# A change to a kernel

A Trainium2 kernel in Tile. Each change is traced through the code before it is run; then its result is given, and at the end why.

## The inputs

From the reference program:

~~~python
D_MODEL = 1024
BATCH = 1
SEQ = 256
DEPTH = 2
N_MIXERS = 2
HEAD_DIM = 64
N_HEADS = D_MODEL // HEAD_DIM
ATTN_WIDTH = N_HEADS * HEAD_DIM
ROPE_THETA = 10000.0
NORM_EPS = 1e-6
NSA_KV_HEADS = 2
NSA_GROUP = N_HEADS // NSA_KV_HEADS
NSA_KV_WIDTH = NSA_KV_HEADS * HEAD_DIM
NSA_BRANCHES = 3
CMP_LEN = 32
CMP_STRIDE = 16
CMP_HIDDEN = 256
SLC_LEN = 64
SLC_TOP = 16
WIN_LEN = 512
NSA_IN = ATTN_WIDTH + 6 * NSA_KV_WIDTH + ATTN_WIDTH + NSA_BRANCHES * N_HEADS
SLC_Q_BLOCK = 32
WIN_Q_BLOCK = 128
DIL_PATTERNS = ((128, 1), (512, 4), (2048, 16))
DIL_GROUP_HEADS = (N_HEADS - 2 * (N_HEADS // 3), N_HEADS // 3, N_HEADS // 3)
DIL_IN = 4 * ATTN_WIDTH
DIL_Q_BLOCK = 32
CHUNK = 64
Q_BLOCK = 128
NEG_INF = -1e30
LN_EPS = 1e-5
RMS_EPS = 1e-6
MLA_HEADS = 8
MLA_Q_RANK = 384
MLA_KV_RANK = 256
MLA_NOPE = 64
MLA_ROPE = 32
MLA_V = 64
SWA_HEADS = 8
SWA_KV_HEADS = 2
SWA_WINDOW = 128
SWA_LEFT_CHUNKS = SWA_WINDOW // CHUNK
FOX_HEADS = 8
CK_HEADS = 8
CK_LEFT_CHUNKS = 8
def setup_inputs(seed=0):
    out = dict(first_inputs(seed))
    for name, value in second_inputs(seed + 1).items():
        if name != "x":
            out[name + "_2"] = value
    return out
def setup_inputs(seed=0):
    import zlib
    import numpy as np
    out = dict(_drawn_inputs(seed))
    spreads = {}
    factors = {'norm_g': 4.83,
     'ada_b': 4.11,
     'nsa_pe_k': 8.0,
     'nsa_pe_v': 8.0,
     'nsa_ck_w1': 3.87,
     'nsa_ck_w2': 3.81,
     'ab_q_norm_2': 8.0,
     'ab_kv_norm_2': 8.0,
     'ab_sinks_2': 8.0,
     'cd_rel_bias_2': 7.991}
    for name, (base, spread) in spreads.items():
        noise = np.random.default_rng([zlib.crc32(name.encode()), seed]).standard_normal(out[name].shape)
        drawn = base * np.exp(spread * noise) if base else spread * noise
        out[name] = jnp.asarray(drawn.astype(out[name].dtype))
    for name, factor in factors.items():
        out[name] = (out[name] * factor).astype(out[name].dtype)
    return out
~~~

## The kernel

This version passes the check below. Parts that the changes do not touch are left out, as marked.

~~~python
from contextlib import ExitStack, nullcontext
import numpy as np
import concourse.bass as bass
import concourse.tile as tile
from concourse import mybir
from concourse._compat import with_exitstack
F32 = mybir.dt.float32
F32R = mybir.dt.float32r
BF = mybir.dt.bfloat16
AF = mybir.ActivationFunctionType
ALU = mybir.AluOpType
AX = mybir.AxisListType
PSUM = bass.MemoryType.PSUM
D = 1024
DFF = 2816
NCMP = 15
ALPHA = float(4.0 ** 0.25)
MASKED = -1e30
SINK, HEAD, ATTN = 300, 60, 1200
UNIT, RAW, NB = 1024, 5, 8
LOWS = 1
ARAW = 3
GATE = 1
PH = (((0, 0), (1, 0), (0, 1), (1, 1)), ((0, 0), (0, 1), (1, 0), (1, 1)))
USEGATE = 1
# ... lines 26 to 31 stand in the diff
ONACT = ((1, 1),)
C_TRI, C_COSQ, C_SINQ, C_COSK, C_SINK = 0, 128, 256, 384, 512
C_MCOS, C_MSIN, C_CADD, C_C01, C_BLK = 640, 704, 768, 798, 828
C_SWQ = 836
C_N = 840
def host_consts():
    f = np.float32
    ident = np.eye(128, dtype=f)
    c = np.zeros((128, C_N), f)
    i = np.arange(128)
    c[:, C_TRI:C_TRI + 128] = (i[:, None] <= i[None, :])
    t = np.arange(256, dtype=f)
    def table(half, inv):
# ... lines 45 to 51 left out
    def put(o, a):
        n = a.shape[1]
        for b in range(2):
            c[:, o + b * n:o + (b + 1) * n] = a[b * 128:(b + 1) * 128]
    put(C_COSQ, cos * f(0.125))
    put(C_SINQ, sin * f(0.125))
# ... lines 58 to 61 left out
    end = 16 * np.arange(NCMP) + 31
    ok = end[None, :] <= np.arange(256)[:, None]
    put(C_CADD, np.where(ok, f(0), f(MASKED)).astype(f))
    put(C_C01, ok.astype(f))
    for h in range(8):
        c[h * NCMP:(h + 1) * NCMP, C_BLK + h] = 1
# ... lines 68 to 82 left out
    return ident, c, m
# ... lines 84 to 86 left out
def body(ctx: ExitStack, tc: tile.TileContext, A: dict, out: bass.AP, stop=None):
    nc = tc.nc
    pe, act, dve, pool = nc.tensor, nc.scalar, nc.vector, nc.gpsimd
    cp = ctx.enter_context(tc.tile_pool(name="cp", bufs=1))
    wp = ctx.enter_context(tc.tile_pool(name="wp", bufs=1))
    ap_ = ctx.enter_context(tc.tile_pool(name="act", bufs=1))
    pp = ctx.enter_context(tc.tile_pool(name="psum", bufs=1, space=PSUM))
    count = [0]
    def nm(s):
        count[0] += 1
        return f"{s}{count[0]}"
    def first(n):
        return tc.high_priority(offset=n)
    banks, turn = {}, {}
    def assign(**kinds):
        banks.clear()
        banks.update(kinds)
    def ps(kind):
        b = banks[kind]
        i = turn.get(kind, 0)
        turn[kind] = i + 1
        return pp.tile([128, 512], F32, tag=f"b{b[i % len(b)]}", name=nm("ps"))
    ident = cp.tile([128, 128], F32, name="ident")
    nc.sync.dma_start(ident, A["k_ident"])
    x = [ap_.tile([128, D], F32, name=f"x{b}") for b in range(2)]
    for b in range(2):
        nc.sync.dma_start(x[b], A["x"][0, b * 128:(b + 1) * 128, :])
    ccol = cp.tile([128, 8], F32, name="ccol")
    nc.sync.dma_start(ccol, A["c_col"])
    gcol = cp.tile([128, 8], F32, name="gcol")
    nc.sync.dma_start(gcol, A["g_col"])
    bcol = cp.tile([128, 16], F32, name="bcol")
    nc.sync.dma_start(bcol, A["b_col"])
# ... lines 120 to 124 left out
    cc = cp.tile([128, C_N], F32, name="cc")
    mask = cp.tile([128, 1536], BF, name="mask")
    identb = cp.tile([128, 128], BF, name="identb")
    dve.tensor_copy(identb, ident)
    def wide(name):
        return ap_.tile([128, D], F32, tag="bc", bufs=5, name=nm(name))
# ... lines 131 to 148 left out
    def opened(name):
        cm = tc.tile_pool(name=name, bufs=1)
        return cm, cm.__enter__()
    def closed(cm):
        cm.__exit__(None, None, None)
    specs, made = [], []
    state = {"next": 0, "live": 0, "gate": None, "hold": False}
# ... lines 156 to 159 left out
    def spec_cols(W, nk, groups):
        for cols in groups:
            step = UNIT // sum(b - a for a, b in cols)
            for k0 in range(0, nk, step):
                spec(W, k0, min(step, nk - k0), cols)
    def raw_tile():
        return wp.tile([128, UNIT], F32, tag="wraw", bufs=RAW, name=nm("wr"))
    def make():
        W, k0, nk, cols = specs[len(made)]
# ... lines 169 to 183 left out
    def get(n):
        state["live"] += n
        state["next"] += n
        pump()
        return made[state["next"] - n:state["next"]]
    def done(n):
        state["live"] -= n
        pump()
    def mm3(p, xt, k, w, kw, c, start, stop):
        products(p, [(xt, k, w, kw)], c, start, stop)
    def products(p, terms, c, start=True, stop=True, after=None):
        n = len(terms)
        for t0 in range(0, n, LOWS):
            group = range(t0, min(t0 + LOWS, n))
            for t in group:
                xt, k, w, kw = terms[t]
                pe.matmul(p, lhsT=xt[0][:, k, :], rhs=w[0][:, kw, c], start=start and t == 0, stop=False)
                pe.matmul(p, lhsT=xt[0][:, k, :], rhs=w[1][:, kw, c], start=False, stop=False)
            for t in group:
                xt, k, w, kw = terms[t]
                pe.matmul(p, lhsT=xt[1][:, k, :], rhs=w[0][:, kw, c], start=False, stop=stop and t == n - 1)
                if after is not None:
                    after(t)
    def dense_cols(xts, nk, n, sink, kind="mm"):
        step = UNIT // n
        units = -(-nk // step)
        ws = get(units)
        for tok in range(2):
            p = ps(kind)[:, :n]
            products(p, [(xts[tok], k, ws[k // step], k % step) for k in range(nk)], slice(0, n),
                     after=lambda k: tok and (k % step == step - 1 or k == nk - 1) and done(1))
            with first(SINK):
                sink(tok, p)
    xh = ap_.tile([128, 8, 256], F32R, name="xh")
    xl = ap_.tile([128, 8, 256], F32R, name="xl")
    def xt_tiles(tok):
        return tuple(t[:, :, tok * 128:(tok + 1) * 128] for t in (xh, xl))
    def dense_T(n, sink, kind="mm"):
        ws = get(4)
        for pair in range(n // 256):
            p = ps(kind)
            for c in range(2):
                cols = slice(pair * 256 + c * 128, pair * 256 + c * 128 + 128)
                o = p[:, c * 256:(c + 1) * 256]
                for k in range(8):
# ... lines 229 to 232 left out
                    if pair == n // 256 - 1 and c and k % 2:
                        done(1)
            with first(SINK):
                sink(pair, p)
    def to_T(src, n, xt, k0):
        p = ps("pt")
        for i in range(n):
            pe.transpose(p[:, i * 128:(i + 1) * 128], src[:, i * 128:(i + 1) * 128], ident)
        v = p[:, :n * 128].rearrange("p (k t) -> p k t", k=n)
        hi, lo = (t[:, k0:k0 + n, :] for t in xt)
        end = act.activation(hi, v, AF.Copy)
        dve.tensor_sub(lo, v, hi.bitcast(F32))
        return end
    def transposes(dst, srcs, eng, width=128):
        p = ps("pt")
        for i, s in enumerate(srcs):
            pe.transpose(p[:width, i * 128:(i + 1) * 128], s, ident)
        v = p[:width, :len(srcs) * 128].rearrange("p (k t) -> p k t", k=len(srcs))
        if eng is act:
            act.activation(dst, v, AF.Copy)
        else:
            dve.tensor_copy(dst, v)
    def blocks(t, n=4):
        return [t[:, i * 128:(i + 1) * 128] for i in range(n)]
    def rstd_of(var, scale, eps):
        v = small(2)
        dve.tensor_scalar(v[:, 0:1], var, scale, eps, op0=ALU.mult, op1=ALU.add)
# ... lines 260 to 265 left out
    def half(h):
        return slice(h * 512, (h + 1) * 512)
    def deepnorm(layer, which, last=False):
        g = row("lg", A[f"ln{which}_g_2"][layer], D)
        b = row("lb", A[f"ln{which}_b_2"][layer], D)
        nxt, stats = [None, None], {}
        def sink(tok, h, p):
            xx = x[tok]
            if h == 0:
                stats[tok] = small(12)
            dve.scalar_tensor_tensor(xx[:, half(h)], xx[:, half(h)], ALPHA, p, op0=ALU.mult, op1=ALU.add)
            dve.bn_stats(stats[tok][:, h * 6:h * 6 + 6], xx[:, half(h)])
            if h == 0:
                return
            mv = small(3)
            dve.bn_aggr(mv[:, 0:2], stats[tok].rearrange("p (c s) -> p c s", c=2))
            r = rstd_of(mv[:, 1:2], 1.0, 1e-5)
            if not last:
                nxt[tok] = xt_tiles(tok)
            for i in range(2):
                c = half(i)
                dve.scalar_tensor_tensor(xx[:, c], xx[:, c], mv[:, 0:1], g[:, c], op0=ALU.subtract, op1=ALU.mult)
                dve.scalar_tensor_tensor(xx[:, c], xx[:, c], r, b[:, c], op0=ALU.mult, op1=ALU.add)
                if last:
                    nc.sync.dma_start(out[0, tok * 128:(tok + 1) * 128, c], xx[:, c])
                else:
                    end = to_T(xx[:, c], 4, nxt[tok], i * 4)
                    if i == GATE:
                        gate = end
            return None if last else gate
        return sink, nxt
    def gated(tok, h, p, g, tp):
        t = tp.tile([128, 512], F32, tag="qq", bufs=2, name=nm("yt"))
        dve.tensor_mul(t, p, g[:, half(h)])
        dve.tensor_add(x[tok][:, half(h)], x[tok][:, half(h)], t)
    def halves_sumsq(tok, h, s):
        act.activation(junk[:, half(h)], x[tok][:, half(h)], AF.Square, accum_out=s[:, h:h + 1])
# ... lines 303 to 305 left out
    def release():
        state["hold"] = False
        if not HOLD:
            state["gate"] = None
        pump()
        state["gate"] = None
    def project_out(xts, sink):
        ws = []
        for tok, h in ((0, 0), (1, 0), (0, 1), (1, 1)):
            if tok == 0:
                ws += get(4)
            p = ps("y")
            state["hold"] = tok + h == 2
            products(p, [(xts[tok], k, ws[h * 4 + k // 2], k % 2) for k in range(8)], slice(0, 512),
                     after=lambda k: tok and k % 2 and done(1))
            with first(SINK):
                end = sink(tok, h, p)
# ... lines 323 to 351 stand in the diff
        if len(dst.shape) == 4:
            c = dst.shape[2]
            t1 = t1[:, :, None, :].to_broadcast([128, H, c, 2 * hd])
            t2 = t2[:, :, None, :].to_broadcast([128, H, c, 2 * hd])
        (pool if n == 512 else dve).tensor_add(dst, t1, t2)
    BLOCKS = ((0, 128), (128, 384))
    def scores(qT, kT, masks=None):
        p = ps("s")
        for tok, (c0, c1) in enumerate(BLOCKS):
            pe.matmul(p[:, c0:c1], lhsT=qT(tok), rhs=kT[:, :c1 - c0], start=True, stop=masks is None)
            if masks is not None:
                l, r, a, b = masks(tok)
                pe.matmul(p[:, c0 + a:c0 + b], lhsT=l, rhs=r, start=False, stop=True)
        return p
    def shifted(s, added, n2, tp, scale=1.0):
        e = tp.tile([128, 384], F32, tag="e", bufs=4, name=nm("e"))
        for i, (c0, c1) in enumerate(BLOCKS):
            state["dve"] = dve.tensor_tensor_reduce(out=e[:, c0:c1], in0=s[:, c0:c1], in1=added[:, 256 - (c1 - c0):], scale=-scale,
                                     scalar=3e38, op0=ALU.add, op1=ALU.min, accum_out=n2[:, i:i + 1])
        return e
    def exps(e, n2, den):
        for i, (c0, c1) in enumerate(BLOCKS):
            act.activation(e[:, c0:c1], e[:, c0:c1], AF.Exp, bias=n2[:, i:i + 1], scale=-1.0, accum_out=den[:, i:i + 1])
        return e
    def av(e, v, o, c0, start, eng, tp, stop=True):
        p = ps("pt")
        for i in range(3):
            pe.transpose(p[:, i * 128:(i + 1) * 128], e[:, i * 128:(i + 1) * 128], ident)
        t = tp.tile([128, 384], F32, tag="eT", bufs=3, name=nm("eT"))
        if eng is act:
            act.activation(t, p[:, :384], AF.Copy)
        else:
            dve.tensor_copy(t, p[:, :384])
        pe.matmul(o[0][:, c0:c0 + 64], lhsT=t[:, 0:128], rhs=v(0), start=start, stop=stop)
        pe.matmul(o[1][:, c0:c0 + 64], lhsT=t[:, 128:256], rhs=v(0), start=start, stop=False)
        pe.matmul(o[1][:, c0:c0 + 64], lhsT=t[:, 256:384], rhs=v(1), start=False, stop=stop)
    windows = [mask[:, i * 256:(i + 1) * 256] for i in range(3)]
    alibi, causal, chunks = (mask[:, a:a + 256] for a in (768, 1024, 1280))
    def chunk_masks(tok):
        return identb, mask[:, 1472:1536], tok * 128 + 64, tok * 128 + 128
    def by_head(t):
        return t.rearrange("p (h d) -> p h d", h=8)
    def close_heads(o, den, oxt, k0, tp):
        rd = tp.tile([128, 8, 2], F32, tag="rd", bufs=2, name=nm("rd"))
        dve.reciprocal(rd, den)
        for tok in range(2):
            t = tp.tile([128, 512], F32, tag="mix", bufs=2, name=nm("mix"))
# ... lines 399 to 405 stand in the diff
        for k0 in order:
            for cols in out_groups:
                for k in range(2):
                    spec(W, k0 + 2 * k, 2, cols[0:1])
    w_nsa, w_dil = A["nsa_w_in"][0], A["dil_w_in"][0]
    w_ab, w_cd = A["ab_w_in_2"][0], A["cd_w_in_2"][0]
    out_groups = [[(0, 512)], [(512, 1024)]]
# ... lines 413 to 423 stand in the diff
    spec_cols(A["ab_w_uq_2"][0], 3, [[(0, 384)], [(384, 768)]])
    spec_cols(A["ab_w_ukv_2"][0], 2, [[(0, 512)], [(512, 1024)]])
    spec_halves(A["ab_w_out_2"][0], (4, 0))
    ffn_groups = [(0, 256)] + [(a, a + 512) for a in range(256, DFF, 512)]
    def spec_ffn(layer):
        wg, wu, wd = A["ffn_w_gate_2"][layer], A["ffn_w_up_2"][layer], A["ffn_w_down_2"][layer]
        def down(g):
            for k in range(ffn_groups[g][0] // 128, ffn_groups[g][1] // 128):
                spec(wd, k, 1, [(0, D)])
        for g, cols in enumerate(ffn_groups):
            spec_cols(wg, 8, [[cols]])
            spec_cols(wu, 8, [[cols]])
# ... lines 436 to 439 left out
    spec_cols(w_cd, 8, [[(0, 512)], [(512, 1024)], [(1024, 1280)], [(1280, 1544)],
                        [(1544, 2056)], [(2056, 2568)], [(2568, 3080)]])
    spec_halves(A["cd_w_out_2"][0], (0, 4))
    spec_ffn(1)
    hc = cp.tile([128, 8], F32, name="hc")
    cs = cp.tile([128, 8], F32, name="cs")
    act.activation(hc, ccol, AF.Tanh, scale=0.5)
    dve.scalar_tensor_tensor(hc, hc, 1.0, ccol, op0=ALU.add, op1=ALU.mult)
    dve.tensor_scalar(cs, hc, 0.5, None, op0=ALU.mult)
    dve.tensor_scalar(bcol[:, 8:16], bcol[:, 8:16], 1.0, None, op0=ALU.add)
    arow = {}
    def ada_rows(rows, new, ahead):
        items = [(r, h, u) for r in rows for h in range(2) for u in range(4)]
        raws, at = [], {"i": 0}
        def load():
            if len(raws) < len(items):
                (name, layer, col), h, u = items[len(raws)]
                raws.append(new().rearrange("p (k n) -> p k n", k=2))
                nc.sync.dma_start(raws[-1], A["ada_w"][layer, u * 256:(u + 1) * 256, col + h * 512:col + h * 512 + 512]
                                  .rearrange("(k p) n -> p k n", p=128))
        def step(after=None):
# ... lines 461 to 465 left out
            if h == 0 and u == 0:
                arow[name] = wide("arow")
                at["b"] = row("ab", A["ada_b"][layer, col:col + D], D)
                at["g"] = row("g1", A["norm_g"][layer], D) if name == "scale" else None
            if u == 0:
                at["ac"] = wp.tile([128, 512], F32, tag="aacc", bufs=2, name=nm("ac"))
            ac, raw = at["ac"], raws[i]
            with behind(after):
                for j in range(2):
                    k = u * 2 + j
                    if k == 0:
                        dve.tensor_scalar(ac, raw[:, j, :], cs[:, k:k + 1], None, op0=ALU.mult)
                    else:
                        dve.scalar_tensor_tensor(ac, raw[:, j, :], cs[:, k:k + 1], ac, op0=ALU.mult, op1=ALU.add)
# ... lines 480 to 482 left out
            p = ps("pt")
            pe.matmul(p, lhsT=ones, rhs=ac, start=True, stop=True)
            dst, br = arow[name][:, half(h)], at["b"][:, half(h)]
            if at["g"] is None:
                dve.tensor_add(dst, p, br)
            else:
                dve.scalar_tensor_tensor(dst, p, 1.0, br, op0=ALU.add, op1=ALU.add)
                dve.tensor_mul(dst, dst, at["g"][:, half(h)])
        for _ in range(ahead):
            load()
        return step
    assign(mm=[0, 1, 2, 3, 4, 5], pt=[6, 7])
    cmN, np_ = opened("nsa")
    xt = [xt_tiles(0), xt_tiles(1)]
    kT = np_.tile([128, 4, 256], F32, name="kT")
    vS = np_.tile([128, 2, 128], F32, name="vS")
    vW = np_.tile([128, 2, 128], F32, name="vW")
    gates = np_.tile([128, 2, 48], F32, name="gates")
    peT = np_.tile([128, 2, 16], F32, name="peT")
    w2k = np_.tile([128, 2, 128], F32, name="w2k")
    w2v = np_.tile([128, 2, 64], F32, name="w2v")
# ... lines 504 to 510 stand in the diff
    xnT = a0.tile([128, 8, 256], F32, name="xnT")
    for tok in range(2):
        r = rms_rstd(x[tok], D)
        xn = wide("xn")
        act.activation(xn, x[tok], AF.Copy, scale=r)
        for h in range(2):
            transposes(xnT[:, h * 4:h * 4 + 4, tok * 128:(tok + 1) * 128], blocks(xn[:, half(h)]), act if h else dve)
    accp = [ps("mm") for _ in range(6)]
    raws = {}
    def load(k):
        raws[k] = []
        for u in range(2):
            raw = raw_tile().rearrange("p (k n) -> p k n", k=4)
            for j in range(2):
                nc.sync.dma_start(raw[:, :, j * 128:(j + 1) * 128],
                                  A["ada_w"][0, u * 512:(u + 1) * 512, j * D + k * 128:j * D + (k + 1) * 128]
# ... lines 527 to 530 left out
    def modulate(k):
        r = raws[k]
        ac = [a0.tile([128, 256], F32, tag="aacc", bufs=4, name=nm("ac")) for _ in range(2)]
        for i in range(2):
            if i < HACT:
                act.activation(ac[i], r[i], AF.Copy, scale=cs[:, i:i + 1])
            else:
                dve.tensor_scalar(ac[i], r[i], cs[:, i:i + 1], None, op0=ALU.mult)
        for j in range(2, 8):
            dve.scalar_tensor_tensor(ac[j % 2], r[j], cs[:, j:j + 1], ac[j % 2], op0=ALU.mult, op1=ALU.add)
        p = ps("pt")
        for i in range(2):
            c = slice(i * 128, (i + 1) * 128)
# ... lines 544 to 548 left out
        hk = a0.tile([128, 256], F32, tag="hk", bufs=2, name=nm("hk"))
        act.activation(hk, xnT[:, k, :], AF.Identity, scale=ab[:, 1:2], bias=ab[:, 0:1])
        for tok in range(2):
            c = slice(tok * 128, (tok + 1) * 128)
            act.activation(xt[tok][0][:, k, :], hk[:, c], AF.Copy)
            dve.tensor_sub(xt[tok][1][:, k, :], hk[:, c], xt[tok][0][:, k, :].bitcast(F32))
    def multiply(k):
        state["next"] += 2
        w = made[state["next"] - 2:state["next"]]
        for gi, (i, c) in enumerate(((0, slice(0, 384)), (0, slice(384, 816)), (1, slice(0, 512)))):
            for tok in range(2):
                mm3(accp[gi * 2 + tok][:, :c.stop - c.start], xt[tok], k, w[i], 0, c, k == 0, k == 7)
    load(0)
    for k in range(8):
        if k < 7:
            load(k + 1)
        with first(HEAD):
# ... lines 566 to 568 left out
    with behind(state["dma"] if CONSTS < 2 else None):
        nc.sync.dma_start(cc, A["k_cc"])
    pump()
    with behind(state["dma"] if CONSTS == 0 else None):
        load_masks()
        nc.sync.dma_start(peT, A["pe_T"])
        for j in range(2):
            nc.sync.dma_start(w2k[:, :, j * 64:(j + 1) * 64], A["nsa_ck_w2"][0].rearrange("(k p) n -> p k n", p=128))
        nc.sync.dma_start(w2v, A["nsa_cv_w2"][0].rearrange("(k p) n -> p k n", p=128))
    multiply(7)
    closed(cmA)
    cmB, pB = opened("nsaB")
    blk = [(pB.tile([128, 16, 30], F32R, name=f"blkh{m}"), pB.tile([128, 16, 30], F32R, name=f"blkl{m}")) for m in range(2)]
    cmK, pK = opened("nsaK")
    kvT = pK.tile([128, 4, 256], F32, name="kvT")
    with first(ATTN):
        pool.tensor_copy(cmask, cc[:, C_CADD:C_CADD + 2 * NCMP].rearrange("p (t n) -> p t n", t=2))
        for tok in range(2):
            dup = pK.tile([128, 4, 2, 64], F32, tag="kvd", bufs=2, name=nm("kvd"))
            act.activation(dup, accp[tok][:, :256].rearrange("p (a d) -> p a d", a=4)[:, :, None, :].to_broadcast([128, 4, 2, 64]), AF.Copy)
            p = ps("pt")
            for i in range(4):
                pe.transpose(p[:, i * 128:(i + 1) * 128], dup[:, i].rearrange("p a d -> p (a d)"), ident)
            v = p.rearrange("p (k t) -> p k t", k=4)
            dve.tensor_copy(kvT[0:64, :, tok * 128:(tok + 1) * 128], v[0:64])
            act.activation(kvT[64:128, :, max(tok * 128 - 1, 0):tok * 128 + 127], v[64:128, :, 1 - tok:], AF.Copy)
        for m in range(2):
            f = pK.tile([128, 16, 30], F32, tag="blk", bufs=2, name=nm("blk"))
            hi, lo = blk[m]
            for g in range(2):
                src = kvT[:, 2 * m + g, 0:1]
                src = bass.AP(tensor=src.tensor, offset=src.offset, ap=[list(src.ap[0]), [2, 16], [16, NCMP]])
                dve.tensor_add(f[:, :, g * NCMP:(g + 1) * NCMP], src, peT[:, m, :, None].to_broadcast([128, 16, NCMP]))
            act.activation(hi, f, AF.Copy)
            dve.tensor_sub(lo, f, hi.bitcast(F32))
    closed(cmK)
    cmQ, pQ = opened("nsaQ")
    def k_side(p, tok, a, b, i):
        r = pQ.tile([128, 2, 2, 64], F32, tag="kd", bufs=2, name=nm("kd"))
        rope(r, p[:, a:b].rearrange("p (g d) -> p g d", g=2), 2, 32, tab(C_COSK, tok, 64), tab(C_SINK, tok, 64), pQ)
        transposes(kT[:, 2 * i:2 * i + 2, tok * 128:(tok + 1) * 128],
                   [r[:, g].rearrange("p a d -> p (a d)") for g in range(2)], act)
    def q_side(tok, g, p):
# ... lines 612 to 618 stand in the diff
        for tok in range(2):
            q_side(tok, 1, accp[4 + tok])
        for tok in range(2):
            k_side(accp[tok], tok, 256, 384, 0)
            p = accp[2 + tok]
            act.activation(vS[:, tok, :], p[:, 0:128], AF.Copy)
            k_side(p, tok, 128, 256, 1)
# ... lines 626 to 634 stand in the diff
            w, l = ws[j // 4], blk[m]
            for i, (a, b) in enumerate(((0, 0), (0, 1), (1, 0))):
# ... lines 637 to 671 stand in the diff
            c = slice(pr * 30, (pr + 1) * 30)
# ... lines 673 to 679 stand in the diff
        act.activation(s, s, AF.Exp)
        if tok == 0:
            dve.tensor_mul(s, s, tab(C_C01, tok, NCMP)[:, None, :].to_broadcast([128, 8, NCMP]))
        dve.tensor_reduce(d8, s, axis=AX.X, op=ALU.add)
        if tok == 0:
            dve.tensor_scalar(d8, d8, 1.0, None, op0=ALU.max)
        dve.reciprocal(d8, d8)
        dve.tensor_mul(d8, d8, gates[:, tok, :].rearrange("p (h b) -> p h b", b=3)[:, g * 8:(g + 1) * 8, 0])
        dve.tensor_mul(s, s, d8[:, :, None].to_broadcast([128, 8, NCMP]))
        pT = ps("pt")
        pe.transpose(pT[:120, :128], s.rearrange("p h n -> p (h n)"), ident)
        t = pC.tile([128, 128], F32, tag="cT", bufs=4, name=nm("cT"))
# ... lines 692 to 698 stand in the diff
        es = []
        for br in range(2):
            s = scores(lambda tok: qr[tok][g][hs, hh // 2, :], kT[hs, 2 * br + g, :])
            n2 = small(2)
            es.append(exps(shifted(s, causal, n2, pC), n2, den[:, 2 * br:2 * br + 2]))
        dve.reciprocal(rd, den)
        h = g * 8 + hh
        dve.tensor_mul(rd.rearrange("p (b t) -> p b t", b=2), rd.rearrange("p (b t) -> p b t", b=2),
                       gates[:, :, h * 3 + 1:h * 3 + 3].rearrange("p t b -> p b t"))
        for br in range(2):
            e, vv = es[br], (vS, vW)[br]
            for i, (c0, c1) in enumerate(BLOCKS):
                r = rd[:, 2 * br + i:2 * br + i + 1]
                if (br, i) in ONACT:
# ... lines 713 to 748 stand in the diff
    def nsa_out(tok, h, p):
        gated(tok, h, p, arow["gate0"], pC)
        halves_sumsq(tok, h, ssq[tok])
        if h:
            s = small(1)
            dve.tensor_add(s, ssq[tok][:, 0:1], ssq[tok][:, 1:2])
            r = rstd_of(s, 1.0 / D, 1e-6)
            xt[tok] = xt_tiles(tok)
            for i in range(2):
                t = pC.tile([128, 512], F32, tag="qq", bufs=2, name=nm("yt"))
                dve.scalar_tensor_tensor(t, x[tok][:, half(i)], r, arow["scale"][:, half(i)], op0=ALU.mult, op1=ALU.mult)
                dve.tensor_add(t, t, arow["shift"][:, half(i)])
                end = to_T(t, 4, xt[tok], i * 4)
# ... lines 762 to 768 stand in the diff
        return finish()
    assign(mm=[0, 1], s=[2, 3], pt=[4, 5], o=[6, 7])
    with tc.tile_pool(name="dil", bufs=1) as dp:
        qT = dp.tile([128, 8, 256], F32, name="qT")
        kT = dp.tile([128, 8, 256], F32, name="kT")
        v = dp.tile([128, 2, D], F32, name="v")
        zs = [dp.tile([128, D], F32, name=f"dz{t}") for t in range(2)]
        oz = [dp.tile([128, D], F32, name=f"do{t}") for t in range(2)]
        nmx = dp.tile([128, 16, 2], F32, name="nmx")
        den = dp.tile([128, 16, 2], F32, name="den")
        ada = ada_rows((("gate1", 1, 2 * D),), lambda: wide("ar"), 2)
        def qk_sink(dst, i, cosn, sinn, eng):
            def sink(tok, p):
                qq = dp.tile([128, 512], F32, tag="qq", bufs=2, name=nm("qq"))
                rope(by_head(qq), by_head(p), 8, 32, tab(cosn, tok, 64), tab(sinn, tok, 64), dp)
                transposes(dst[:, i * 4:i * 4 + 4, tok * 128:(tok + 1) * 128], blocks(qq), eng)
            return sink
        def v_sink(i):
            return lambda tok, p: act.activation(v[:, tok, half(i)], p, AF.Copy)
        def z_sink(i):
            return lambda tok, p: silu2(p, zs[tok][:, half(i)], dp)
        def dil_heads(g):
            o = [ps("o"), ps("o")]
            for hh in range(8):
                h = g * 8 + hh
                hs = slice((h % 2) * 64, (h % 2) * 64 + 64)
# ... lines 795 to 797 left out
                av(e, lambda b: v[:, b, h * 64:(h + 1) * 64], o, hh * 64, True, (act, dve)[hh % 2], dp)
                ada(state["dve"] if PACE else None)
            rd = dp.tile([128, 8, 2], F32, tag="rd", bufs=2, name=nm("rd"))
            dve.reciprocal(rd, den[:, g * 8:(g + 1) * 8, :])
            for tok in range(2):
                dve.tensor_mul(by_head(oz[tok][:, half(g)]), by_head(o[tok]), rd[:, :, tok:tok + 1].to_broadcast([128, 8, 64]))
        for i in range(2):
            dense_cols(xt, 8, 512, qk_sink(qT, i, C_COSQ, C_SINQ, act))
            dense_cols(xt, 8, 512, qk_sink(kT, i, C_COSK, C_SINK, act))
            dense_cols(xt, 8, 512, v_sink(i))
        for i in range(2):
            dense_cols(xt, 8, 512, z_sink(i))
        with first(ATTN):
            dil_heads(0)
            dil_heads(1)
            oxt = [None, None]
            parts = ((0, 6), (6, 11), (11, 16))
            for tok in range(2):
                nmin, w, sg = small(1), dp.tile([128, 16], F32, tag="w16", bufs=2, name=nm("w16")), small(4)
                dve.tensor_reduce(nmin, nmx[:, :, tok], axis=AX.X, op=ALU.min)
                act.activation(w, nmx[:, :, tok], AF.Exp, bias=nmin, scale=-1.0)
# ... lines 819 to 825 left out
                for i, (a, b) in enumerate(parts):
                    c = slice(a * 64, b * 64)
                    dve.scalar_tensor_tensor(oz[tok][:, c], oz[tok][:, c], sg[:, i:i + 1], zs[tok][:, c], op0=ALU.mult, op1=ALU.mult)
                oxt[tok] = xt_tiles(tok)
                for h in range(2):
                    to_T(oz[tok][:, half(h)], 4, oxt[tok], h * 4)
        assign(y=[0, 1, 2, 3], pt=[6, 7])
        xt = [None, None]
        fg = row("fg", A["final_g"], D)
        ssq = [small(2) for _ in range(2)]
        def dil_out(tok, h, p):
# ... lines 837 to 840 left out
            if h:
# ... lines 842 to 844 left out
                xt[tok] = xt_tiles(tok)
                for i in range(2):
                    c = half(i)
                    dve.scalar_tensor_tensor(x[tok][:, c], x[tok][:, c], r, fg[:, c], op0=ALU.mult, op1=ALU.mult)
                    end = to_T(x[tok][:, c], 4, xt[tok], i * 4)
                    if i == GATE:
                        gate = end
                return gate
        project_out(oxt, dil_out)
    if stop in ("dil", "dil0"):
        return finish()
    def ffn(layer, xt, last):
        assign(d=[0, 1, 2, 3], gu=[4, 5, 6], pt=[7])
        with tc.tile_pool(name=f"ffn{layer}", bufs=1) as fp:
            sink, nxt = deepnorm(layer, 2, last)
            acc = [[ps("d"), ps("d")] for _ in range(2)]
            def down(parts, sink=None):
                ks = [(hid, k - ffn_groups[g][0] // 128, k) for hid, g in parts
                      for k in range(*(c // 128 for c in ffn_groups[g]))]
                ws = get(len(ks))
                for tok in range(2):
                    for h in range(2):
# ... lines 867 to 871 left out
                        if sink is not None:
                            with first(SINK):
                                end = sink(tok, h, acc[tok][h])
# ... lines 875 to 882 left out
                hid = [fp.tile([128, 4, 256], F32R, tag="hh", bufs=2, name=nm("hh")),
                       fp.tile([128, 4, 256], F32R, tag="hl", bufs=2, name=nm("hl"))]
# ... lines 885 to 913 left out
    assign(mm=[0, 1], s=[2, 3], pt=[4, 5], o=[6, 7])
    with tc.tile_pool(name="ab", bufs=1) as bp:
# ... lines 916 to 950 left out
        def uq_sink(i):
            def sink(tok, p):
                t = stage("mq")[:, :384].rearrange("p (h d) -> p h d", h=4)
                p4 = p.rearrange("p (h d) -> p h d", h=4)
                act.activation(t[:, :, :64], p4[:, :, :64], AF.Copy)
                rope(t[:, :, 64:96], p4[:, :, 64:96], 4, 16, tab(C_MCOS, tok, 32), tab(C_MSIN, tok, 32), bp)
                transposes(qT[tok][:96, i * 4:i * 4 + 4, :], [t[:, j, :] for j in range(4)], act, 96)
            return sink
        def ukv_sink(i):
            def sink(tok, p):
                t = stage("mk")[:, :384].rearrange("p (h d) -> p h d", h=4)
                p4 = p.rearrange("p (h d) -> p h d", h=4)
                act.activation(t[:, :, :64], p4[:, :, :64], AF.Copy)
                dve.tensor_copy(v[:, tok, i * 4:i * 4 + 4, :], p4[:, :, 64:128])
                dve.tensor_copy(t[:, :, 64:96], krs[tok].to_broadcast([128, 4, 32]))
                transposes(kT[:96, i * 4:i * 4 + 4, tok * 128:(tok + 1) * 128], [t[:, j, :] for j in range(4)], act, 96)
# ... lines 967 to 975 left out
        oxt = [xt_tiles(0), xt_tiles(1)]
# ... lines 977 to 1000 left out
        assign(y=[0, 1, 2, 3], pt=[6, 7])
        sink, xt = deepnorm(0, 1)
# ... lines 1003 to 1005 left out
    xt = ffn(0, xt, False)
    if stop == "ffn0":
        return finish()
    assign(mm=[0, 1], s=[2, 3], pt=[4, 5], o=[6, 7])
    with tc.tile_pool(name="cd", bufs=1) as dp:
# ... lines 1011 to 1038 left out
            c = ps("pt")
# ... lines 1040 to 1057 left out
        oxt = [xt_tiles(0), xt_tiles(1)]
# ... lines 1059 to 1078 left out
        assign(y=[0, 1, 2, 3], pt=[6, 7])
        sink, xt = deepnorm(1, 1)
# ... lines 1081 to 1114 left out
~~~

## The check

Each version is built for the chip and then run in the instruction-level simulator with its race detector on. The run must end, and the outputs must be finite and agree with the reference within bounds. A version can fail by a data race, a semaphore race, a deadlock, NaN or inf, wrong values, a read of memory that it has not written, or a refusal by the build. The simulator fills memory that was never written with NaN and refuses most reads of bytes that still belong to an earlier tile. Tile gives a tile its slot at its first write; tiles of one tag take their slots in the order in which the code first writes them, while other ready work may be reordered; a deadlock over slots is found when the kernel is built. The race detector takes semaphore waits and drains, with what follows from them, as order. Queue order serves between TensorE's matmuls and transposes, except in the row-tile case below; on another engine it does not order a compute instruction's write after an earlier compute instruction's read, whatever the distance. It also counts as data races, when nothing orders them, two engines on one PSUM bank and 32-partition quadrant, reads included; two matmuls from different row tiles of one tiling mode into one bank and quadrant; and two Pool instructions in which different Q7 cores both read or both write the same 16 partitions, the cores being counted from each operand's start partition. A wait on an engine's compute instruction covers its earlier compute instructions. Most reads of SBUF or PSUM bytes last written under another tensor's name are refused, padding included.

## Change 1, to the kernel above

~~~diff
--- before.py
+++ after.py
@@ -26,6 +26,10 @@
 HOLD = 1
 CONSTS = 2
 HACT = 2
+KPR, CPR = 300, 60
+ADAS = (2, 2)
+NB1 = dict(mm=[0], c=[0], s=[1, 2, 3], pt=[6, 7], o=[4, 5])
+NB2 = dict(y=[0, 3], s=[1, 2], pt=[6, 7], o=[4, 5])
 CMPAT = 1
 LAST2 = 0
 PACE = True
@@ -323,29 +327,36 @@
             if h:
                 state["gate"] = end
         release()
+    def half_products(xts, accs, k0, passes, ws, sink=None):
+        for tok, h in passes:
+            if accs[tok][h] is None:
+                accs[tok][h] = ps("y")
+            state["hold"] = sink is not None and tok == 1
+            products(accs[tok][h], [(xts[tok], k0 + k, ws[h * 2 + k // 2], k % 2) for k in range(4)], slice(0, 512),
+                     start=sink is None, stop=sink is not None, after=lambda k: tok and k % 2 and done(1))
+            if sink is not None:
+                with first(SINK):
+                    gate = sink(tok, h, accs[tok][h])
+                if h:
+                    state["gate"] = gate
+        if sink is not None:
+            release()
     def project_halves(xts, sink, order):
-        accs = [[ps("y"), ps("y")] for _ in range(2)]
-        for k0 in order:
-            end = k0 == order[1]
-            ws = get(4)
-            for a, b in PH[end]:
-                tok, h = (a, b)
-                state["hold"] = end and tok == 1
-                products(accs[tok][h], [(xts[tok], k0 + k, ws[h * 2 + k // 2], k % 2) for k in range(4)], slice(0, 512),
-                         start=not end, stop=end, after=lambda k: tok and k % 2 and done(1))
-                if end:
-                    with first(SINK):
-                        gate = sink(tok, h, accs[tok][h])
-                    if h:
-                        state["gate"] = gate
-        release()
+        accs = [[None, None], [None, None]]
+        half_products(xts, accs, order[0], ((0, 0), (1, 0), (0, 1), (1, 1)), get(4))
+        half_products(xts, accs, order[1], ((0, 0), (0, 1), (1, 0), (1, 1)), get(4), sink)
     def tab(o, tok, n):
         return cc[:, o + tok * n:o + (tok + 1) * n]
     def rope(dst, src, H, hd, cos, sin, tp):
         n = H * 2 * hd
         b = 2 if n < 512 else 1
-        t1 = tp.tile([128, n], F32, tag=f"rt{n}a", bufs=b, name=nm("rt")).rearrange("p (h d) -> p h d", h=H)
-        t2 = tp.tile([128, n], F32, tag=f"rt{n}b", bufs=b, name=nm("rt")).rearrange("p (h d) -> p h d", h=H)
+        if tp is None:
+            t = wide("rt")
+            t1, t2 = t[:, :n], t[:, 512:512 + n]
+        else:
+            t1 = tp.tile([128, n], F32, tag=f"rt{n}a", bufs=b, name=nm("rt"))
+            t2 = tp.tile([128, n], F32, tag=f"rt{n}b", bufs=b, name=nm("rt"))
+        t1, t2 = (t.rearrange("p (h d) -> p h d", h=H) for t in (t1, t2))
         dve.tensor_mul(t1, src, cos[:, None, :].to_broadcast([128, H, 2 * hd]))
         dve.tensor_mul(t2[:, :, :hd], src[:, :, hd:], sin[:, None, :hd].to_broadcast([128, H, hd]))
         dve.tensor_mul(t2[:, :, hd:], src[:, :, :hd], sin[:, None, hd:].to_broadcast([128, H, hd]))
@@ -399,7 +410,7 @@
             dve.tensor_mul(by_head(t), by_head(o[tok]), rd[:, :, tok:tok + 1].to_broadcast([128, 8, 64]))
             to_T(t, 4, oxt[tok], k0)
     def silu2(p, dst, tp):
-        t = tp.tile([128, 512], F32, tag="th", bufs=1, name=nm("th"))[:p.shape[0], :p.shape[1]]
+        t = dst if tp is None else tp.tile([128, 512], F32, tag="th", bufs=1, name=nm("th"))[:p.shape[0], :p.shape[1]]
         act.activation(t, p, AF.Tanh, scale=0.5)
         dve.scalar_tensor_tensor(dst, t, 1.0, p, op0=ALU.add, op1=ALU.mult)
     def spec_halves(W, order):
@@ -413,11 +424,11 @@
     for k in range(8):
         spec(w_nsa, k, 1, [(1024, 1792), (2816, 2864)])
         spec(w_nsa, k, 1, [(512, 1024)])
-    spec_cols(w_nsa, 8, [[(0, 512)]])
     spec_cols(A["nsa_ck_w1"][0], 16, [[(0, 256)]])
+    spec_cols(w_nsa, 8, [[(0, 512)], [(2304, 2816)]])
     spec_cols(A["nsa_cv_w1"][0], 16, [[(0, 256)]])
-    spec_cols(w_nsa, 8, [[(2304, 2816)], [(1792, 2304)]])
-    spec_cols(A["nsa_w_out"][0], 8, out_groups)
+    spec_cols(w_nsa, 8, [[(1792, 2304)]])
+    spec_halves(A["nsa_w_out"][0], (4, 0))
     spec_cols(w_dil, 8, [[(a, a + 512)] for a in (0, 1024, 2048, 512, 1536, 2560, 3072, 3584)])
     spec_cols(A["dil_w_out"][0], 8, out_groups)
     spec_cols(w_ab, 8, [[(0, 384)], [(384, 672)], [(672, 1184)], [(1184, 1440)]])
@@ -504,7 +515,7 @@
     cmask = np_.tile([128, 2, NCMP], BF, name="cmask")
     kbd = [np_.tile([128, 30], F32, name=f"kbd{g}") for g in range(2)]
     vbd = [np_.tile([128, 8, 64], F32, name=f"vbd{g}") for g in range(2)]
-    qp = [[np_.tile([128, 4, 128], F32, name=f"qp{t}{g}") for g in range(2)] for t in range(2)]
+    qp = [[None, None], [None, None]]
     qr = [[np_.tile([128, 4, 128], F32, name=f"qr{t}{g}") for g in range(2)] for t in range(2)]
     zs = [np_.tile([128, D], F32, name=f"zs{t}") for t in range(2)]
     cmA, a0 = opened("ada0")
@@ -612,7 +623,8 @@
         t = wide("q")
         qf, qq = t[:, :512], t[:, 512:]
         act.activation(qf, p, AF.Copy)
-        rope(by_head(qq), by_head(qf), 8, 32, tab(C_COSQ, tok, 64), tab(C_SINQ, tok, 64), pQ)
+        rope(by_head(qq), by_head(qf), 8, 32, tab(C_COSQ, tok, 64), tab(C_SINQ, tok, 64), None)
+        qp[tok][g] = np_.tile([128, 4, 128], F32, tag=f"qp{tok}", bufs=1, name=nm("qp"))
         transposes(qp[tok][g], blocks(qf), act)
         transposes(qr[tok][g], blocks(qq), dve)
     with first(SINK):
@@ -626,9 +638,12 @@
             act.activation(vW[:, tok, :], p[:, 256:384], AF.Copy)
             act.activation(gates[:, tok, :], p[:, 384:432], AF.Tanh, scale=0.5)
         dve.tensor_scalar(gates, gates, 1.0, 0.25, op0=ALU.add, op1=ALU.mult)
-    assign(mm=[4, 5], c=[2, 3], pt=[6, 7])
-    dense_cols(xt, 8, 512, lambda tok, p: q_side(tok, 0, p))
-    def compress(m, tp):
+    closed(cmQ)
+    cmC, pC = opened("nsaC")
+    assign(**NB1)
+    def spare(n):
+        return pC.tile([128, 384], F32, tag="e", bufs=4, name=nm("e"))[:, :n]
+    def compress(m):
         ws = get(4)
         p = ps("c")
         for j in range(16):
@@ -637,35 +652,37 @@
                 pe.matmul(p[:30, :256], lhsT=l[a][:, j, :], rhs=w[b][:, j % 4, :],
                           start=j == 0 and i == 0, stop=j == 15 and i == 2)
         done(4)
-        h2 = tp.tile([128, 256], F32, tag="h2", bufs=1, name=nm("h2"))
-        silu2(p[:30, :256], h2[:30], tp)
-        hT = tp.tile([128, 2, 30], F32, tag="hT", bufs=2, name=nm("hT"))
-        p = ps("pt")
-        for j in range(2):
-            pe.transpose(p[:, j * 30:(j + 1) * 30], h2[:30, j * 128:(j + 1) * 128], ident[:30, :30])
-        act.activation(hT, p[:, :60].rearrange("p (j n) -> p j n", j=2), AF.Copy, scale=0.5)
+        with first(CPR):
+            h2 = spare(256)
+            silu2(p[:30, :256], h2[:30], None)
+            hT = pC.tile([128, 2, 30], F32, tag="hT", bufs=2, name=nm("hT"))
+            p = ps("pt")
+            for j in range(2):
+                pe.transpose(p[:, j * 30:(j + 1) * 30], h2[:30, j * 128:(j + 1) * 128], ident[:30, :30])
+            act.activation(hT, p[:, :60].rearrange("p (j n) -> p j n", j=2), AF.Copy, scale=0.5)
         return hT
-    hT = compress(0, pQ)
-    p = ps("c")
-    for j in range(2):
-        pe.matmul(p[:, :30], lhsT=w2k[:, j, :], rhs=hT[:, j, :], start=j == 0, stop=j == 1)
-    for g in range(2):
-        dve.memset(kbd[g], 0.0)
-        for s in range(2):
-            h = slice(s * 64, s * 64 + 64)
-            act.activation(kbd[g][h, s * NCMP:(s + 1) * NCMP], p[h, g * NCMP:(g + 1) * NCMP], AF.Copy, scale=0.125)
-    hT = compress(1, pQ)
-    for g in range(2):
-        p = ps("c")
-        rep = pQ.tile([128, 2, 8, NCMP], F32, tag="rep", bufs=2, name=nm("rep"))
-        for j in range(2):
-            act.activation(rep[:, j], hT[:, j, None, g * NCMP:(g + 1) * NCMP].to_broadcast([128, 8, NCMP]), AF.Copy)
-            pe.matmul(p[:120, :64], lhsT=rep[:, j].rearrange("p a n -> p (a n)"), rhs=w2v[:, j, :], start=j == 0, stop=j == 1)
-        dve.tensor_mul(vbd[g][:120], p[:120, None, :64].to_broadcast([120, 8, 64]),
-                       cc[:120, C_BLK:C_BLK + 8, None].to_broadcast([120, 8, 64]))
-    closed(cmQ)
-    closed(cmB)
-    cmC, pC = opened("nsaC")
+    def keys():
+        hT = compress(0)
+        with first(CPR):
+            p = ps("pt")
+            for j in range(2):
+                pe.matmul(p[:, :30], lhsT=w2k[:, j, :], rhs=hT[:, j, :], start=j == 0, stop=j == 1)
+            for g in range(2):
+                dve.memset(kbd[g], 0.0)
+                for s in range(2):
+                    h = slice(s * 64, s * 64 + 64)
+                    act.activation(kbd[g][h, s * NCMP:(s + 1) * NCMP], p[h, g * NCMP:(g + 1) * NCMP], AF.Copy, scale=0.125)
+    def values():
+        hT = compress(1)
+        with first(CPR):
+            for g in range(2):
+                p = ps("pt")
+                rep = spare(240).rearrange("p (j a n) -> p j a n", j=2, a=8)
+                for j in range(2):
+                    act.activation(rep[:, j], hT[:, j, None, g * NCMP:(g + 1) * NCMP].to_broadcast([128, 8, NCMP]), AF.Copy)
+                    pe.matmul(p[:120, :64], lhsT=rep[:, j].rearrange("p a n -> p (a n)"), rhs=w2v[:, j, :], start=j == 0, stop=j == 1)
+                dve.tensor_mul(vbd[g][:120], p[:120, None, :64].to_broadcast([120, 8, 64]),
+                               cc[:120, C_BLK:C_BLK + 8, None].to_broadcast([120, 8, 64]))
     def cmp_probs(tok, g):
         p = ps("s")
         for pr in range(4):
@@ -673,7 +690,7 @@
             pe.matmul(p[:, c], lhsT=qp[tok][g][:, pr, :], rhs=kbd[g], start=True, stop=False)
             pe.matmul(p[:, c], lhsT=identb, rhs=cmask[:, tok, None, :].to_broadcast([128, 2, NCMP]), start=False, stop=True)
         p3 = p[:, :120].rearrange("p (h n) -> p h n", h=8)
-        s = pC.tile([128, 8, NCMP], F32, tag="cs", bufs=2, name=nm("cs"))
+        s = spare(8 * NCMP).rearrange("p (h n) -> p h n", h=8)
         m8, d8 = small(8), small(8)
         dve.tensor_reduce(m8, p3, axis=AX.X, op=ALU.max, negate=True)
         dve.tensor_add(s, p3, m8[:, :, None].to_broadcast([128, 8, NCMP]))
@@ -692,7 +709,7 @@
         act.activation(t[:120], pT[:120, :128], AF.Copy)
         return t
     def cmp_part(t, g, o):
-        pe.matmul(o, lhsT=t[:120], rhs=vbd[g][:120].rearrange("p h d -> p (h d)"), start=True, stop=False)
+        pe.matmul(o, lhsT=t[:120], rhs=vbd[g][:120].rearrange("p h d -> p (h d)"), start=False, stop=True)
     def nsa_head(g, hh, o):
         hs = slice((hh % 2) * 64, (hh % 2) * 64 + 64)
         den, rd = small(4), small(4)
@@ -713,36 +730,47 @@
                     act.activation(e[:, c0:c1], e[:, c0:c1], AF.Copy, scale=r)
                 else:
                     dve.tensor_scalar(e[:, c0:c1], e[:, c0:c1], r, None, op0=ALU.mult)
-            av(e, lambda b: vv[:, b, g * 64:(g + 1) * 64], o, hh * 64, False, act, pC, stop=hh == 7 and br == 1)
+            av(e, lambda b: vv[:, b, g * 64:(g + 1) * 64], o, hh * 64, False, act, pC, stop=False)
     oxt = [None, None]
     ada = ada_rows((("gate0", 0, 2 * D), ("scale", 1, D), ("shift", 1, 0)),
                    lambda: pC.tile([128, D], F32, tag="araw", bufs=ARAW, name=nm("ar")), ARAW)
-    assign(mm=[0], s=[1, 2, 3], pt=[4, 5], o=[6, 7])
-    with first(ATTN):
-        probs = [cmp_probs(tok, 1) for tok in range(2)]
-    for g in (1, 0):
-        o = [ps("o"), ps("o")]
-        dense_cols(xt, 8, 512, lambda tok, p: silu2(p, zs[tok][:, half(g)], pC))
+    def nsa_group(g):
         with first(ATTN):
+            o = [ps("o"), ps("o")]
             for tok in range(2):
-                cmp_part(probs[tok], g, o[tok])
+                pe.matmul(o[tok], lhsT=identb, rhs=mask[:, None, 1024:1152].to_broadcast([128, 4, 128]), start=True, stop=False)
             for hh in range(8):
                 nsa_head(g, hh, o)
-                for _ in range(2):
+                for _ in range(ADAS[1 - g]):
                     ada(state["dve"])
-                if g and hh == CMPAT:
-                    probs = [cmp_probs(tok, 0) for tok in range(2)]
             for tok in range(2):
+                cmp_part(probs[g][tok], g, o[tok])
                 dve.tensor_mul(zs[tok][:, half(g)], o[tok], zs[tok][:, half(g)])
-                if g == 1:
-                    continue
-                oxt[tok] = xt_tiles(tok)
-                for h in range(2):
-                    to_T(zs[tok][:, half(h)], 4, oxt[tok], h * 4)
+                to_T(zs[tok][:, half(g)], 4, oxt[tok], g * 4)
+    def z_sink(g):
+        return lambda tok, p: silu2(p, zs[tok][:, half(g)], None)
+    probs = [None, None]
+    with first(KPR):
+        keys()
+        probs[1] = [cmp_probs(tok, 1) for tok in range(2)]
+    dense_cols(xt, 8, 512, lambda tok, p: q_side(tok, 0, p))
+    dense_cols(xt, 8, 512, z_sink(1))
+    probs[0] = [cmp_probs(tok, 0) for tok in range(2)]
+    values()
+    dense_cols(xt, 8, 512, z_sink(0))
+    oxt = [xt_tiles(0), xt_tiles(1)]
+    nsa_group(1)
+    assign(**NB2)
+    accs = [[None, None], [None, None]]
+    ws = get(4)
+    half_products(oxt, accs, 4, ((0, 0), (1, 0)), ws)
+    nsa_group(0)
     for _ in range(24):
         ada()
     closed(cmC)
-    assign(y=[0, 1, 2, 3], pt=[6, 7])
+    closed(cmB)
+    assign(y=[1, 2], pt=[6, 7])
+    half_products(oxt, accs, 4, ((0, 1), (1, 1)), ws)
     xt = [None, None]
     cmC, pC = opened("nsaD")
     ssq = [small(2) for _ in range(2)]
@@ -762,7 +790,7 @@
                 if i == GATE:
                     gate = end
             return gate
-    project_out(oxt, nsa_out)
+    half_products(oxt, accs, 0, ((0, 0), (0, 1), (1, 0), (1, 1)), get(4), nsa_out)
     closed(cmC)
     closed(cmN)
     if stop == "nsa":
~~~

### Trace

1. Hunks in order.
   - Constants: KPR, CPR, ADAS, NB1 and NB2 are added.
   - `project_halves` is split into `half_products`, with accumulators allocated lazily.
   - `rope` and `silu2` accept `tp` None. `rope` then takes one `wide` tile (tag bc), and `silu2` uses `dst` as its temporary.
   - Weight specs are reordered, and nsa_w_out becomes `spec_halves(..., (4, 0))`.
   - `qp` becomes one slot per token.
   - `cmQ` closes earlier, and `cmB` stays open under `nsaC`.
   - `compress`, values and `cs` use `spare` (tag e, 4 slots).
   - `cmp_part` moves to the end of the accumulation, and a zero matmul starts `o`.
   - The output projection is split around `nsa_group(0)`, with `nsa_out` as sink in PH order.

2. Weight order: does each `get` meet its own units? ck_w1 has step 1024//256 = 4, so 4 units. Each 512-column set has step 2, so 4 units.
   - Specs: ck, (0,512), (2304,2816), cv, (1792,2304), then w_out 4 + 4.
   - Calls: `keys` get(4), dense `q_side` g=0, `z_sink(1)`, `values`, `z_sink(0)`, get(4), get(4).
   - Column 1792 begins z (1024 + 768), so half 1 is 2304:2816. All seven match.

3. w_out units for k0=4 are (k 4-5, cols 0-511), (k 6-7, same), (k 4-5, cols 512-1023), (k 6-7, same). `ws[h * 2 + k // 2]` gives h=0: 0,1 and h=1: 2,3.
   - The first call, passes (0,0),(1,0), runs done(1) at tok 1, k=1 and 3: two units, both fully read.
   - The other two stay live over `nsa_group(0)`, which calls no `get`, and are released by pass (1,1). Live units stay at or below 4 of NB = 8. The hidden body of `pump` is not judged.

4. PSUM banks. `accp` held 0 to 5.
   - `compress(0)` takes bank 0, whose old tile is read last by `k_side(accp[0], ...)`, earlier in code.
   - Scores take 1, 2 and 3, whose `accp` readers are the kv, `k_side`, vS, vW and gates code. `o` takes 4 and 5, read last by `q_side(tok, 1, ...)`.
   - Bank 0 then serves c, mm, mm, mm, mm, c, mm, mm in turn, each tile read before the next one's first write in code order.
   - Under NB2, y has turn 0 and 1: banks 0 and 3. Group 0 scores use 1 and 2 only, `o` uses 4 and 5 again, pt 6 and 7.
   - After `assign(y=[1, 2], ...)` the turn is 2 and 3, giving banks 1 and 2. The four accumulators sit in 0, 3, 1, 2, and nothing else is assigned to 0 or 3 while they are open.

5. Can one group's `start` clear another's bits? Each y bank holds one group: start at k0=4, t=0, then start False with k0=0, stop at the end. The Trainium skill's PSUM page says a first matmul clears the bits of the whole bank in the quadrants written. Only one accumulation lives in each bank.

6. The `o` group starts with `identb` times `mask[:, None, 1024:1152]` over 4 × 128 = 512 columns. Is that slice zero?
   - `causal` is mask 1024:1280. For token block 1, `added[:, 256 - 256:]` begins at its column 0, so 1024:1152 is added for queries 128-255 against keys 0-127.
   - All those keys are visible, so the value must be 0 for the passing version to be right.
   - The matmul writes 0 on all partitions and sets every bit. The `av` matmuls have start False and add; `cmp_part` adds over 512 columns with stop True, before the `tensor_mul` that reads `o`.
   - Both operands are bf16 in SBUF and the output is one fp32 bank: legal.

7. `qp[tok]` has one slot. The g=1 tile is read by `cmp_probs(tok, 1)`, which stands before `q_side(tok, 0)`.
   - That reader needs `kbd`, which needs `compress(0)`, ck weights, bank 0 and pt, all earlier in code and none waiting on `q_side` g=0.
   - `cmp_probs(tok, 0)` comes after the new tile is written. Running the code in text order meets no slot held by a later instruction, so no cycle.

8. Tag e: h2, s, s, then s, s for g=0, then h2, rep, rep, then two per head. The fifth request needs h2 free; its last reader is the transpose into `hT`. Heads hold two of four.
   - `cT` has four slots for four live probs. `hT` has two slots for two tiles.
   - Unwritten columns of a spare are not read: h2 rows :30 over 256 columns, s over 120, rep 2·8·15 = 240.

9. Tag bc: `q_side` takes q and rt, both dead after the transposes, with five slots.
   - The ada rows then take ab, gate0, ab, g1, scale, ab, shift. At the last ab the first ab is already finished, and at shift the second ab and g1 are too, so a slot is free.
   - There are 24 items: 16 steps in group 1, 8 in group 0, where the later calls find none left.

10. Does anything use `pQ` after `closed(cmQ)`? `q_side` g=0 calls `rope(..., None)` and uses `wide` and `np_` only; `k_side` ran before. `compress` uses `pC`. The new `silu2` calls pass None: Tanh writes `dst`, then VectorE reads it and `p` and writes the same addresses. Tile orders that pair. Close order cmQ, cmC, cmB, cmN is nested. A late tag in `np_` has a precedent in `wp` tag aacc, first requested after `nsaC` opens.

11. `oxt` and `xt` are slices of the same `xh`, `xl`. Group 1 `to_T` writes k 4-7 after the last `dense_cols(xt, ...)`, in the same tiles, so the write-after-read is tracked. `half_products(oxt, accs, 4, ...)` reads only k 4-7; group 0 writes 0-3.
    - In the final pass, `nsa_out(0, 1)` overwrites token columns 0:128. Both tok 0 products are before it, and tok 1 reads 128:256.

12. Space. Bytes per partition in the nsaC phase: qp falls from 8192 to 4096, th 2048 and cs about 1024 go, hT adds 512, and blk (4 × 1920 = 7680) stays open. Net is about +1024.
    - Visible items: cp about 7400, ap_ 45056, np_ about 33100, pC about 25600, blk 7680, raw 20480, aacc 4096. The weights are hidden, and 8 × 8192 = 65536 is an inference. That is about 209000 against about 212,800.
    - `junk`, `ones` and `small` are declared in left-out lines, so the total cannot be closed. Slack is thin, and no printed line shows an overflow.

13. Row tiles: each score tile comes from one head parity, and the next tile in that bank waits for its readers. The K=30 transposes write a fresh pt tile and the keys matmul takes another. Nothing crosses row tiles in one live bank.

14. Weighing: no printed line leads to a race, cycle, unwritten read or wrong value. The riskiest new access is adding onto `o` with start False; the zero matmul with `start=True` over all 512 columns closes it. The remaining risk is the SBUF total. The forecast is a pass.

Verdict before the run: it passes the check (chance of passing: 79 in 100).

### Result

The version passed the check.

## Why change 1 passed

A near version deadlocked:

~~~text
DeadlockException: Deadlock detected!
Tile ar457_2007 (needed by I-2008, InstDMACopy from kernel.py::468) is waiting for a slot of tag 'araw' of pool 'nsaC' (bufs=3); all of that tag's slots are held by ar406_1801, ar419_1849, ar420_1853.
Tile ps444_1959 (needed by I-1960, InstMatmult from kernel.py::371) is waiting for a slot of tag 'b1' of pool 'psum' (bufs=1); all of that tag's slots are held by ps425_1878.
Tile ps447_1968 (needed by I-1969, InstMatmult from kernel.py::371) is waiting for a slot of tag 'b2' of pool 'psum' (bufs=1); all of that tag's slots are held by ps427_1880.
[cut]
~~~

From that version to this one:

~~~diff
--- before.py
+++ after.py
@@ -30,5 +30,5 @@
 ADAS = (2, 2)
 NB1 = dict(mm=[0], c=[0], s=[1, 2, 3], pt=[6, 7], o=[4, 5])
-NB2 = dict(y=[0, 1, 3, 2], s=[1, 2], pt=[6, 7], o=[4, 5])
+NB2 = dict(y=[0, 3], s=[1, 2], pt=[6, 7], o=[4, 5])
 CMPAT = 1
 LAST2 = 0
@@ -328,7 +328,8 @@
                 state["gate"] = end
         release()
-    def half_products(xts, accs, k0, passes, sink=None):
-        ws = get(4)
+    def half_products(xts, accs, k0, passes, ws, sink=None):
         for tok, h in passes:
+            if accs[tok][h] is None:
+                accs[tok][h] = ps("y")
             state["hold"] = sink is not None and tok == 1
             products(accs[tok][h], [(xts[tok], k0 + k, ws[h * 2 + k // 2], k % 2) for k in range(4)], slice(0, 512),
@@ -342,7 +343,7 @@
             release()
     def project_halves(xts, sink, order):
-        accs = [[ps("y"), ps("y")] for _ in range(2)]
-        half_products(xts, accs, order[0], ((0, 0), (1, 0), (0, 1), (1, 1)))
-        half_products(xts, accs, order[1], ((0, 0), (0, 1), (1, 0), (1, 1)), sink)
+        accs = [[None, None], [None, None]]
+        half_products(xts, accs, order[0], ((0, 0), (1, 0), (0, 1), (1, 1)), get(4))
+        half_products(xts, accs, order[1], ((0, 0), (0, 1), (1, 0), (1, 1)), get(4), sink)
     def tab(o, tok, n):
         return cc[:, o + tok * n:o + (tok + 1) * n]
@@ -761,6 +762,7 @@
     nsa_group(1)
     assign(**NB2)
-    accs = [[ps("y"), ps("y")] for _ in range(2)]
-    half_products(oxt, accs, 4, ((0, 0), (1, 0), (0, 1), (1, 1)))
+    accs = [[None, None], [None, None]]
+    ws = get(4)
+    half_products(oxt, accs, 4, ((0, 0), (1, 0)), ws)
     nsa_group(0)
     for _ in range(24):
@@ -768,5 +770,6 @@
     closed(cmC)
     closed(cmB)
-    assign(pt=[6, 7])
+    assign(y=[1, 2], pt=[6, 7])
+    half_products(oxt, accs, 4, ((0, 1), (1, 1)), ws)
     xt = [None, None]
     cmC, pC = opened("nsaD")
@@ -788,5 +791,5 @@
                     gate = end
             return gate
-    half_products(oxt, accs, 0, ((0, 0), (0, 1), (1, 0), (1, 1)), nsa_out)
+    half_products(oxt, accs, 0, ((0, 0), (0, 1), (1, 0), (1, 1)), get(4), nsa_out)
     closed(cmC)
     closed(cmN)
~~~

The easiest place to break is the set of projection accumulators left open across `nsa_group(0)`. They are read only in `nsa_out`, after products that need group 0's half of `oxt`, and each PSUM tag has one slot.

The near version used `y=[0, 1, 3, 2]` and wrote all four before the group, while its scores had `s=[1, 2]`. Bank 1 then held `accs[0][1]` and bank 2 `accs[1][1]`. The message fits: ps425_1878 holds 'b1', ps427_1880 holds 'b2', and ps444_1959 and ps447_1968 wait for them. These are likely those accumulators and group 0's first scores. The scores need banks freed only after `nsa_out`, and `nsa_out` needs the scores. The 'araw' wait likely follows, since `ada(state["dve"])` is paced behind the stuck heads.

Here `y=[0, 3]` serves only passes (0,0) and (1,0) before the group. The other two wait until after it under `assign(y=[1, 2], pt=[6, 7])`. The turn is then 2 and 3, giving banks 1 and 2, whose score tiles have earlier readers. `ws` keeps their two weight units. The rule, one slot per tag held until its last reader, comes from the message and the code.

On a chip. No chip run of this version is shown, and a pass in the simulator leaves that open.

The trace in hindsight. The forecast was right. Step 4 decided it: banks 0 and 3 stay open across group 0, scores use 1 and 2, and the late pair takes 1 and 2 by turn. Steps 3 and 5 support it. Steps 3, 9 and 12 rested partly on left-out lines: `pump`, `row`, and the weight tiles with `junk`, `ones` and `small`. The build settles that the space fits and that no slot cycle arises. The agreement with the reference supports the inference that mask columns 1024:1152 are zero, though those lines are not printed.

To carry over. When a PSUM accumulation is left open across another phase, list the banks that phase takes, following the `turn` counter through each `assign`, and check that none is held by a tile whose last reader depends on that phase.
